# A change to a kernel

A Trainium2 kernel in raw Bass. Each change is traced through the code before it is run; then its result is given, and at the end why.

## The inputs

From the reference program:

~~~python
D_MODEL = 1024
BATCH = 1
SEQ = 512
DEPTH = 1
N_Q_HEADS = 16
N_KV_HEADS = 2
HEAD_DIM = 64
Q_PER_KV = N_Q_HEADS // N_KV_HEADS
WINDOW = 128
BLOCK = 128
ROPE_THETA = 500000.0
ROPE_DIM = HEAD_DIM // 4
ATTN_W = N_Q_HEADS * HEAD_DIM
KV_W = N_KV_HEADS * HEAD_DIM
CONV_CH = D_MODEL
CONV_WIDTH = 31
D_FF = 2816
PLE_DIM = 256
EPS = 1e-6
NEG_INF = -1e30
SPLIT_SIZES = (ATTN_W, KV_W, KV_W, 2 * CONV_CH, 2 * D_MODEL)
D_IN = sum(SPLIT_SIZES)
CHUNK = 64
MIX_WIDTH = D_MODEL
POOL_WIDTH = MIX_WIDTH // 2
POOL_WINDOWS = (2, 4, 8, 16)
POOL_GROUPS = len(POOL_WINDOWS)
POOL_GROUP_DIM = POOL_WIDTH // POOL_GROUPS
DN_WIDTH = MIX_WIDTH - POOL_WIDTH
DN_HEADS = 4
DN_HEAD_DIM = DN_WIDTH // DN_HEADS
CONV_K = 4
IN_COLS = POOL_WIDTH + 4 * DN_WIDTH + 2 * DN_HEADS
MEM_LEN = 256
XA_HEADS = 4
XA_HEAD_DIM = D_MODEL // XA_HEADS
D_FF_2 = 4 * D_MODEL
_drawn_inputs = setup_inputs
def setup_inputs(seed=0):
    out = dict(first_inputs(seed))
    for name, value in second_inputs(seed + 1).items():
        if name != "x":
            out[name + "_2"] = value
    return out
def setup_inputs(seed=0):
    import zlib
    import numpy as np
    out = dict(_drawn_inputs(seed))
    spreads = {}
    factors = {'q_norm': 8.0,
     'k_norm': 8.0,
     'sinks': 8.0,
     'dw_b': 4.417,
     'conv_ln_g': 2.899,
     'conv_ln_b': 8.0,
     'ffn2_norm': 2.922,
     'ple_gate_norm': 5.893,
     'a_log_2': 3.201,
     'dt_bias_2': 8.0,
     'dn_out_norm_g_2': 4.824,
     'norm_xattn_g_2': 8.0,
     'mem_norm_g_2': 8.0,
     'norm_mlp_g_2': 7.014}
    for name, (base, spread) in spreads.items():
        noise = np.random.default_rng([zlib.crc32(name.encode()), seed]).standard_normal(out[name].shape)
        drawn = base * np.exp(spread * noise) if base else spread * noise
        out[name] = __import__('jax').numpy.asarray(drawn.astype(out[name].dtype))
    for name, factor in factors.items():
        out[name] = (out[name] * factor).astype(out[name].dtype)
    return out
~~~

## The kernel

This version passes the check below. Parts that the changes do not touch are left out, as marked.

~~~python
import numpy as np
T, D = 512, 1024
EPS = 1e-6
NHEAD, NKV = 16, 2
DFF, DFF2, MEM = 2816, 4096, 256
DNH = 4
NEG = -1e30
def gain_layout():
    out, at = {}, 0
    for name, n in (("ffn1_norm", 8), ("mix_norm", 8), ("q_norm", 1), ("k_norm", 1), ("sinks", 16),
                    ("dw_w", 248), ("dw_b", 8), ("conv_ln_g", 8), ("conv_ln_b", 8), ("ffn2_norm", 8),
                    ("ple_norm", 8), ("ple_gate_norm", 8), ("norm_mix_g_2", 8), ("pool_scale_2", 4),
# ... lines 13 to 17 left out
def shape_constants():
# ... lines 19 to 35 left out
    mask = np.where((delta >= 0) & (delta < 128), np.float32(0.0), np.float32(NEG))
    inv = (np.float32(500000.0) ** (-np.arange(0, 16, 2, dtype=np.float32) / np.float32(16))).astype(np.float32)
    ang = (np.arange(T, dtype=np.float32)[None, :] * inv[:, None]).astype(np.float32)
    cos, sin = np.cos(ang), np.sin(ang)
    ct, st = np.ones((128, T), np.float32), np.zeros((128, T), np.float32)
    for i in range(128):
        if d[i] < 16:
            ct[i] = cos[d[i] % 8]
# ... lines 44 to 58 stand in the diff
        self.known = first.new if first else None
        self.new, self.sems = {}, {}
class Engine:
# ... lines 62 to 68 left out
    def tick(self, kind, *names, by=1):
        kind = f"{self.tag}_{kind}"
        self.count[kind] = self.count.get(kind, 0) + by
        for name in names:
            assert name not in self.book.new, name
            self.book.new[name] = kind, self.count[kind]
        return self.sem(kind), by
    def wait_ge(self, *name):
        if self.book.known is None:
            return
        kind, value = self.book.known[name]
        if self.met.get(kind, 0) < value:
            self.met[kind] = value
            self.e.wait_ge(self.sem(kind), value)
def build(nc, io, book, plan):
# ... lines 84 to 88 left out
    MUL, ADD, SUB = ALU.mult, ALU.add, ALU.subtract
    GL, GN = gain_layout()
    ctx = ExitStack()
    with ctx:
# ... lines 93 to 95 left out
        def at(name, off, shape, dt=F32):
            n = 2 if dt == BF16 else 4
            for s in shape[1:]:
                n *= s
            assert base + off + n <= limit, (name, base + off + n - limit)
            return nc.alloc_sbuf_tensor_at(name, shape, dt, offset=base + off)
# ... lines 102 to 109 left out
        RAWS, WS = 3, 3
        Hh, Hl = glob("Hh", [128, 8, T], F32R), glob("Hl", [128, 8, T], F32R)
        LOW = cursor[0]
        cursor[0] += 16384
        whi = [glob(f"whi{i}", [128, 1024], F32R) for i in range(WS)]
        wlo = [glob(f"wlo{i}", [128, 1024], F32R) for i in range(WS)]
        PB = cursor[0]
# ... lines 117 to 119 left out
        scr = [glob(f"scr{i}", [128, T]) for i in range(6)]
# ... lines 121 to 123 left out
        gains = glob("gains", [128, GN])
        small = glob("small", [128, 512])
        CB = cursor[0]
# ... lines 127 to 133 stand in the diff
        banks = [ctx.enter_context(nc.psum_tensor(f"ps{i}", [128, T], F32)) for i in range(8)]
        A_hi = {t: [at(f"{t}Ah0", LOW, [128, 8, T], F32R), at(f"{t}Ah1", PB + 16384, [128, 8, T], F32R)] for t in ("f1", "f2", "f3")}
# ... lines 136 to 155 left out
        ph, pl = at("ph", PB + 54272, [128, 2, T], F32R), at("pl", PB + 58368, [128, 2, T], F32R)
# ... lines 157 to 163 left out
            off[0] += n
            return at(name, off[0] - n, shape, dt)
# ... lines 166 to 171 stand in the diff
        vb = ph2("vb", [128, 4, 4, 128])
        aT = ph2("aT", [128, 4, 4, 128])
        rows = ph2("rows", [128, 2, T])
        o_up = off[0]
        up = ph2("up", [128, 4, 528])
# ... lines 177 to 182 stand in the diff
        off[0] = PB
        mh, ml = ph2("mh", [128, 8, MEM], F32R), ph2("ml", [128, 8, MEM], F32R)
# ... lines 185 to 204 left out
        pieces, ends, held_by, bank_of, starts_at = [], {}, {}, {}, [0]
# ... lines 206 to 217 left out
        def ps(key):
            return banks[bank_of[key]]
# ... lines 220 to 232 left out
        def tensor_program(pe):
            e = pe.e
            def take(key, pin=False):
                b = ring.pop(0)
                if not pin:
                    ring.append(b)
                bank_of[key] = b
                if b in held_by:
                    pe.wait_ge("free", held_by[b])
                held_by[b] = key
                return banks[b]
            def piece(name, row, nk, cols, width=128):
                i = len(pieces)
                pieces.append({"name": name, "row": row, "nk": nk, "cols": cols, "width": width, "n": nk * width, "at": starts_at[0]})
                starts_at[0] += 128 * nk * width
                h = whi[i % WS][:, :].rearrange("p (k c) -> p k c", c=width)
                lo = wlo[i % WS][:, :].rearrange("p (k c) -> p k c", c=width)
                return i, h, lo
            def gemm(key, name, row, nk, cols, xh, xl, xn, k0=0, n=T, part=None, pin=False):
# ... lines 252 to 255 left out
                while k < nk:
                    m = min(8, nk - k)
                    i, h, lo = piece(name, row + k, m, cols)
# ... lines 259 to 465 left out
            def conv4(i):
                gemm(("cv", i), "w_in_2", 0, 8, [(512 + 128 * i, 128)], Hh, Hl, "mix2")
            def other(what, i):
                gemm((what, i), "w_in_2", 0, 8, [({"pi": 0, "zg": 2048}[what] + 128 * i, 128)], Hh, Hl, "mix2")
# ... lines 470 to 472 left out
                    columns(("qk", i), scr[3 + i % 3], ps(("cols", "k" if i >= 4 else "q")), 4, 4 * (i % 4))
# ... lines 474 to 493 left out
            for b in range(4):
                sl = slice(128 * b, 128 * b + 128)
# ... lines 496 to 505 left out
            def chunk(h):
                bg = take(("bg", h))
                e.matmul(bg[:, :], cg[32:36, 32 + h:33 + h].to_broadcast([4, 128]), grow, start=True, stop=True).then_inc(*pe.tick("rows", ("bg", h)))
                bb = take(("bb", h))
                e.matmul(bb[:, :], cg[0:4, h:h + 1].to_broadcast([4, 128]), brow, start=True, stop=True).then_inc(*pe.tick("rows", ("bb", h)))
                kk, kq = take(("kk", h)), take(("kq", h))
                pe.wait_ge("qk", 4 + h)
                for blk in range(4):
                    sl, sq = slice(128 * blk, 128 * blk + 128), slice(4 + 128 * blk, 132 + 128 * blk)
                    ins = e.matmul(kk[:, sl], qkv[:, 4 + h, sq], qkv[:, 4 + h, sq], start=True, stop=True)
                ins.then_inc(*pe.tick("kk", ("kk", h)))
                pe.wait_ge("qk", h)
                for blk in range(4):
                    sl, sq = slice(128 * blk, 128 * blk + 128), slice(4 + 128 * blk, 132 + 128 * blk)
                    ins = e.matmul(kq[:, sl], qkv[:, 4 + h, sq], qkv[:, h, sq], start=True, stop=True)
                ins.then_inc(*pe.tick("kk", ("kq", h)))
# ... lines 522 to 527 left out
            chunk(1)
            conv4(9)
            chunk(2)
            chunk(3)
            conv4(10)
            def turned(key, h, src):
                b = take(key)
# ... lines 535 to 581 stand in the diff
                pe.wait_ge("whi", i_p)
                pe.wait_ge("hi", "pool", g)
                pe.wait_ge("lo", "pool", g)
                e.matmul(b[:, :], wp_h[:, g, :], Hh[:, g, :], start=True, stop=False)
                e.matmul(b[:, :], wp_h[:, g, :], Hl[:, g, :], start=False, stop=False)
# ... lines 587 to 596 stand in the diff
                ins.then_inc(*pe.tick("uw", ("u", h)))
                pe.wait_ge("kbg", h)
                for blk in range(4):
                    ins = e.matmul(c_[:, 128 * blk:128 * blk + 128], kbg[:, h, blk, :], TT[:, h, blk, :], start=True, stop=True)
                ins.then_inc(*pe.tick("uw", ("w", h)))
            def first_half(j):
                gemm(("w2", j), "w_out_2", 0, 4, [(128 * j, 128)], Yph, Ypl, "yp", part="first")
# ... lines 604 to 611 left out
            for c in range(4):
# ... lines 613 to 627 left out
                if c < 3:
                    b = take(("kv", c))
                    pe.wait_ge("kdec", 3)
# ... lines 631 to 639 stand in the diff
                    pe.wait_ge("qg", h)
                    pe.wait_ge("aT", h)
# ... lines 642 to 660 left out
            def v_x(half, between):
                two = [take(("xv", half, 0)), take(("xv", half, 1))]
                for m in range(4):
                    if m in between:
                        between[m]()
                    i, h, lo = piece("w_xv_2", 2 * m, 2, [(512 * half, 512)], 512)
                    for kk in range(2):
                        k = 2 * m + kk
                        for a in range(2):
                            mt = slice(128 * a, 128 * a + 128)
                            pe.wait_ge("whi", i)
                            e.matmul(two[a][:, :], mh[:, k, mt], h[:, kk, :], start=k == 0, stop=False)
                            e.matmul(two[a][:, :], ml[:, k, mt], h[:, kk, :], start=False, stop=False)
                            pe.wait_ge("wlo", i)
                            ins = e.matmul(two[a][:, :], mh[:, k, mt], lo[:, kk, :], start=False, stop=k == 7)
                    ins.then_inc(*pe.tick("gemm", ("piece", i), *([("gemm", ("xv", half))] if m == 3 else [])))
                ends["xv", half] = len(pieces)
            def scores_x(h):
                two = [take(("xs", h, 0)), take(("xs", h, 1))]
# ... lines 680 to 741 left out
            def weights(upto):
                for i in range(before.get("at", 0), min(upto, len(plan))):
                    c, r = plan[i], i % RAWS
                    if i >= RAWS:
                        sp.wait_ge("whi", i - RAWS)
                        if not is_early(i - RAWS):
                            sp.wait_ge("wlo", i - RAWS)
                    n = c["n"]
                    src = io["w"][c["at"]:c["at"] + 128 * n].rearrange("(p f) -> p f", p=128)
                    e.dma_start(raw[r][:, 0:n], src).then_inc(*sp.tick(f"raw{r}", ("raw", i), by=16))
                    if is_early(i):
                        sp.wait_ge("kept", i)
                        sp.wait_ge("piece", i - WS)
                        e.dma_start(wlo[i % WS][:, 0:n].bitcast(F32), early_at(i)).then_inc(*sp.tick(f"lo{i % WS}", ("wlo", i), by=16))
                    before["at"] = i + 1
# ... lines 757 to 797 left out
        def scalar_program(act):
            e = act.e
            before = {}
            def weights(upto):
                for i in range(before.get("at", 0), min(upto, len(plan))):
                    n = plan[i]["n"]
                    act.wait_ge("raw", i)
                    if i >= WS:
                        act.wait_ge("piece", i - WS)
                    e.copy(whi[i % WS][:, 0:n], raw[i % RAWS][:, 0:n]).then_inc(*act.tick("whi", ("whi", i)))
                    before["at"] = i + 1
            def after(key):
                weights(ends[key] + 2)
# ... lines 811 to 901 left out
                act.wait_ge("gemm", ("rope", tile))
# ... lines 903 to 1066 left out
                norm_tile("mix2", "norm_mix_g_2", j, x[:, j, :], Hh)
# ... lines 1068 to 1079 left out
            def conv4(i):
                s = scr[i % 3][:, :] if i < 8 else vb[:, i - 8, :, :].rearrange("p b c -> p (b c)")
                act.wait_ge("cv_c", i)
                e.activation(qkv[:, i, 4:516], s, AF.Silu).then_inc(*act.tick("silu", ("cv", i)))
# ... lines 1084 to 1115 left out
            e.activation(a2, a2, AF.Exp, scale=-1.0).then_inc(*act.tick("ab", ("ab2",)))
# ... lines 1117 to 1134 left out
            e.copy(tc[:, 0:16], ps("bt2")[:, 0:16]).then_inc(*act.tick("tc", ("tc0",), ("free", "bt2")))
            e.copy(tc[:, 16:48], ps("bt")[:, 0:32]).then_inc(*act.tick("tc", ("tc1",)))
# ... lines 1137 to 1142 left out
            flat = lambda t, h: t[:, h, :, :].rearrange("p b c -> p (b c)")
            def chunk(h):
# ... lines 1145 to 1151 left out
                e.activation(flat(Xm, h), flat(Xm, h), AF.Exp, scale=-1.0).then_inc(*act.tick("decay", ("decay", h)))
                e.activation(flat(Tm, h), ps(("bg", h))[:, :], AF.Exp).then_inc(*act.tick("decay", ("eg", h), ("free", ("bg", h))))
            def zgate(i):
                act.wait_ge("zg_r", i)
                e.activation(zt[:, i, :], zt[:, i, :], AF.Silu).then_inc(*act.tick("silu", ("z", i)))
            after(("pi", 3))
            chunk(0)
            after(("cv", 8))
            chunk(1)
            after(("cv", 9))
# ... lines 1162 to 1206 stand in the diff
                act.wait_ge("pl", 3)
                e.activation(scr[po[g]][:, :], ps(("po", g))[:, :], AF.Copy, scale=gcol("pool_scale_2", g)).then_inc(
# ... lines 1209 to 1225 stand in the diff
                act.wait_ge("o", c)
                if c >= 2:
                    act.wait_ge("cols", ("on", c - 2))
                e.activation(scr[c % 2][:, :], ps(("o", c))[:, :], AF.Square).then_inc(*act.tick("sq", ("on_sq", c)))
            def on_high(c):
                deviation(("on", c), 4, 1.0 / 128)
            def yd_high(c):
                act.wait_ge("on", c)
                names = [("hi", "yd", h) for h in range(4)] if c == 3 else []
                e.copy(Ydh[:, :, 128 * c:128 * c + 128], scr[4 + c % 2][:, :].rearrange("p (h c) -> p h c", h=4)).then_inc(*act.tick("hi", ("ydh", c), *names))
# ... lines 1236 to 1247 left out
            for j in range(8):
                after(("w2", j))
                act.wait_ge("x", "w2", j)
                if j == 0:
                    act.wait_ge("gemm", ("po", 3))
                    act.wait_ge("cols", "mix2")
                norm_tile("xq", "norm_xattn_g_2", j, x[:, j, :], Hh)
            def q_x(j):
# ... lines 1256 to 1258 left out
                e.copy(qx[:, j, :], ps(("xq", j))[:, :]).then_inc(*act.tick("qx", ("qx", j), ("free", ("xq", j))))
# ... lines 1260 to 1269 left out
            def turn_x(h):
                for mb in range(2):
# ... lines 1272 to 1274 left out
                    e.copy(PX[h % 2][:, mb, :], ps(("xt", h, mb))[:, :]).then_inc(*act.tick("PX", ("PX", h, mb), ("free", ("xt", h, mb))))
# ... lines 1276 to 1279 left out
            def v_x(half):
                act.wait_ge("gemm", ("xv", half))
                act.wait_ge("r", "mem")
                for a in range(2):
                    e.activation(vm[:, a, 512 * half:512 * half + 512], ps(("xv", half, a))[:, :], AF.Copy,
                                 scale=cols(("r", "mem"), 2)[:, a:a + 1]).then_inc(
# ... lines 1286 to 1353 left out
        def vector_program(dve):
            e = dve.e
            before = {}
            def weights(upto):
                for i in range(before.get("at", 0), min(upto, len(plan))):
                    n = plan[i]["n"]
                    h, src = whi[i % WS][:, 0:n], raw[i % RAWS][:, 0:n]
                    if not is_early(i):
                        dve.wait_ge("raw", i)
                        dve.wait_ge("whi", i)
                        if i >= WS:
                            dve.wait_ge("piece", i - WS)
                        e.tensor_tensor(wlo[i % WS][:, 0:n], src, h.bitcast(F32), SUB).then_inc(*dve.tick("wlo", ("wlo", i)))
                    before["at"] = i + 1
# ... lines 1368 to 1375 left out
            def after(key):
                weights(ends[key] + 2)
            def low(dst, src, hi, xn, k, *more):
                dve.wait_ge("hi", xn, k)
                e.tensor_tensor(dst, src, hi.bitcast(F32), SUB).then_inc(*dve.tick("lo", ("lo", xn, k), *more))
# ... lines 1381 to 1671 left out
                e.tensor_copy(eb[:, j, :], ps(("pl", j))[:, :]).then_inc(*dve.tick("eb", ("eb", j), ("free", ("pl", j))))
# ... lines 1673 to 1713 left out
                norm_tile("mix2", "norm_mix_g_2", j, x[:, j, :], Hh, Hl)
# ... lines 1715 to 1724 left out
            flat = lambda t, h: t[:, h, :, :].rearrange("p b c -> p (b c)")
            def conv4_in(i):
                dve.wait_ge("R", "mix2")
                dve.wait_ge("gemm", ("cv", i))
                times_R(qkv[:, i, 4:516], ps(("cv", i))[:, :], "cv", ("cv_r", i), ("free", ("cv", i)))
            def conv4(i):
                s = scr[i % 3][:, :] if i < 8 else flat(vb, i - 8)
                dve.wait_ge("cv_r", i)
                if i == 4:
                    dve.wait_ge("qkv0")
                for k in range(4):
                    src, wk = qkv[:, i, 1 + k:513 + k], gcol("conv_w_2", 4 * i + k)
                    if k == 0:
                        if i < 8 and i not in (4, 5, 6):
                            dve.wait_ge("cv", {7: 4, 0: 6, 1: 7, 2: 5, 3: 0}[i])
                        ins = e.tensor_scalar(s, src, wk, None, MUL)
                    else:
                        dve.wait_ge("cv_k", i, k - 1)
                        ins = e.scalar_tensor_tensor(out=s, in0=src, scalar=wk, in1=s, op0=MUL, op1=ADD)
                    ins.then_inc(*dve.tick("cv", ("cv_k", i, k), *([("cv_c", i)] if k == 3 else [])))
# ... lines 1745 to 1771 left out
            e.tensor_scalar(a1, zt[32:36, 2, :], dtb, None, ADD).then_inc(*dve.tick("ab", ("ab_a",)))
# ... lines 1773 to 1776 left out
            e.scalar_tensor_tensor(out=a1, in0=a1, scalar=0.0, in1=a2, op0=ALU.max, op1=ADD).then_inc(*dve.tick("ab", ("ab4",)))
# ... lines 1778 to 1781 left out
            for c in range(4):
                sl = slice(128 * c, 128 * c + 128)
# ... lines 1784 to 1787 left out
            e.tensor_tensor(dv, gv[:, :, 127:128].to_broadcast([4, 4, 128]), gv, SUB).then_inc(*dve.tick("ab", ("drow",)))
# ... lines 1789 to 1810 left out
            def tcol(what, h):
                a = {"beta": 0, "dec": 64, "beg": 80}[what]
# ... lines 1813 to 1884 stand in the diff
            def keys(h):
                dve.wait_ge("kt", 3)
                dve.wait_ge("beg")
                dve.wait_ge("vv", 3)
                e.tensor_tensor(kbg[:, h, :, :], p4(("kt", h)), tcol("beg", h), MUL).then_inc(*dve.tick("kbg", ("kbg", h)))
                e.tensor_tensor(kdec[:, h, :, :], p4(("kt", h)), tcol("dec", h), MUL).then_inc(*dve.tick("kbg", ("kdec", h), ("free", ("kt", h))))
# ... lines 1891 to 1894 left out
            chunk(0)
            after(("cv", 8))
            conv4_in(8)
            chunk(1)
            after(("cv", 9))
            conv4_in(9)
# ... lines 1901 to 1945 stand in the diff
            def pool_low(g):
                dve.wait_ge("po", g)
                low(Ypl[:, g, :], scr[(4, 5, 2, 3)[g]][:, :], Yph[:, g, :], "yp", g)
            def on_unit(c):
                s3 = scr[4 + c % 2][:, :].rearrange("p (h c) -> p h c", h=4)
                sl = slice(128 * c, 128 * c + 128)
# ... lines 1952 to 1960 left out
                e.tensor_tensor(scr[4 + c % 2][:, :], scr[4 + c % 2][:, :], ps(("R", ("on", c)))[:, :], MUL).then_inc(
# ... lines 1962 to 1965 left out
                e.tensor_tensor(Ydl[:, :, sl], s3, Ydh[:, :, sl].bitcast(F32), SUB).then_inc(*dve.tick("lo", ("ydl", c), *names))
            def new_state(c):
                cur, nxt = St[c % 2], St[(c + 1) % 2]
                dve.wait_ge("kv", c)
                if c == 0:
                    dve.wait_ge("lo", "pool", 3)
                    dve.wait_ge("hi", "pool", 3)
# ... lines 1973 to 1984 left out
            for c in range(1, 4):
# ... lines 1986 to 1988 left out
                e.tensor_tensor(vn[c % 2][:, :, :], u_[:, :, c, :], ps(("wS", c))[:, :].rearrange("p (h c) -> p h c", h=4), SUB).then_inc(
# ... lines 1990 to 2115 left out
        def pool_program(pool):
            e = pool.e
            pool.wait_ge("gemm", last_down("f1"))
            e.memset(upad[:, :, 0:32], 0.0).then_inc(*pool.tick("zero", ("up0",)))
            pool.wait_ge("gemm", ("pg", 7))
# ... lines 2121 to 2130 stand in the diff
            tensor_program(Engine(e, "pe", book, make))
        if plan is None:
            plan = pieces
        @block.sync
        def _(e):
            sync_program(Engine(e, "sp", book, make))
        @block.scalar
# ... lines 2138 to 2152 left out
def kernel(**inputs):
# ... lines 2154 to 2156 left out
    glob, c1, c2, mask = shape_constants()
# ... lines 2158 to 2178 left out
    weights = {n: a[n].reshape(-1, a[n].shape[-1]) for n in {c["name"] for c in plan}}
    weights["attn_proj"] = weights["attn_proj"].reshape(2, 8, 64, D).transpose(1, 0, 2, 3).reshape(D, D)
    w = []
    for c in plan:
        rows = weights[c["name"]][128 * c["row"]:128 * (c["row"] + c["nk"])]
        got = [np.zeros((rows.shape[0], n), np.float32) if f is None else rows[:, f:f + n] for f, n in c["cols"]]
        piece = got[0] if len(got) == 1 else np.concatenate(got, axis=1)
# ... lines 2186 to 2192 left out
~~~

## The check

Each version is built for the chip and then run in the instruction-level simulator with its race detector on. The run must end, and the outputs must be finite and agree with the reference within bounds. A version can fail by a data race, a semaphore race, a deadlock, NaN or inf, wrong values, a read of memory that it has not written, or a refusal by the build. The simulator fills memory that was never written with NaN and refuses most reads of bytes that still belong to an earlier tile. The race detector takes semaphore waits and drains, with what follows from them, as order. Queue order serves between TensorE's matmuls and transposes, except in the row-tile case below; on another engine it does not order a compute instruction's write after an earlier compute instruction's read, whatever the distance. It also counts as data races, when nothing orders them, two engines on one PSUM bank and 32-partition quadrant, reads included; two matmuls from different row tiles of one tiling mode into one bank and quadrant; and two Pool instructions in which different Q7 cores both read or both write the same 16 partitions, the cores being counted from each operand's start partition. A wait on an engine's compute instruction covers its earlier compute instructions. Most reads of SBUF or PSUM bytes last written under another tensor's name are refused, padding included.

## Change 1, to the kernel above

~~~diff
--- before.py
+++ after.py
@@ -44,15 +44,17 @@
             st[i] = -sin[d[i] % 8] if d[i] < 8 else sin[d[i] % 8]
     c1[:, 128:640] = ct
     c1[:, 640:1152] = st
-    c2 = np.zeros((128, 1088), np.float32)
+    c2 = np.zeros((128, 384), np.float32)
     j, i = np.arange(128)[:, None], np.arange(128)[None, :]
     c2[:, 0:128] = j <= i
-    for lv in range(7):
+    j, i = np.arange(128)[:, None] % 32, np.arange(32)[None, :]
+    for lv in range(5):
         s = 1 << lv
-        c2[:, 128 + 128 * lv:256 + 128 * lv] = ((j // (2 * s)) == (i // (2 * s))) & (j // s % 2 == 0) & (i // s % 2 == 1)
+        c2[:, 128 + 32 * lv:160 + 32 * lv] = ((j // (2 * s)) == (i // (2 * s))) & (j // s % 2 == 0) & (i // s % 2 == 1)
+    c2[:, 288:320] = j == i
     t = np.arange(16)
     for g, w in enumerate((2, 4, 8, 16)):
-        c2[:, 1024 + 16 * g:1040 + 16 * g] = (w / np.minimum(t + 1, w))[None, :]
+        c2[:, 320 + 16 * g:336 + 16 * g] = (w / np.minimum(t + 1, w))[None, :]
     return glob, c1, c2, mask
 class Book:
     def __init__(self, first):
@@ -127,7 +129,7 @@
         c1 = at("c1", CB, [128, 1152])
         maskB = at("maskB", CB + 4608, [128, 256], BF16)
         identB = at("identB", CB + 5120, [128, 128], BF16)
-        c2 = at("c2", CB, [128, 1088])
+        c2 = at("c2", CB, [128, 384])
         ident, ones, epsc = cg[:, 0:128], cg[:, 128:256], cg[:, 256:257]
         perm, ropeC, ropeS = c1[:, 0:128], c1[:, 128:640], c1[:, 640:1152]
         inclT = c2[:, 0:128]
@@ -166,6 +168,7 @@
         qkv = ph2("qkv", [128, 12, 516])
         zt = ph2("zt", [128, 4, T])
         Xm, LT = at("Xm", LOW, [128, 4, 4, 128]), at("LT", LOW + 8192, [128, 4, 4, 128])
+        XA = at("XA", LOW, [128, 16, 64])
         Tm = ph2("Tm", [128, 4, 4, 128])
         o_TT = off[0]
         TT = ph2("TT", [128, 4, 4, 128])
@@ -177,6 +180,12 @@
         St = [at(f"St{i}", o_up + 2048 * i, [128, 4, 128]) for i in range(2)]
         vn = [at(f"vn{i}", o_up + 4096 + 2048 * i, [128, 4, 128]) for i in range(2)]
         u_, wT = vb, Tm
+        blk32 = lambda t: t.rearrange("p (m c) -> p m c", c=32)
+        SL, TTs, Tms, Xs = (blk32(scr[i][:, :]) for i in range(4))
+        held = [Xs] + [blk32(Tm[:, i, :, :].rearrange("p b c -> p (b c)")) for i in range(4)]
+        LTm, TTm = (t.rearrange("p h b c -> p (h b) c") for t in (LT[:, :, :, :], TT[:, :, :, :]))
+        masks32 = lambda lv: c2[:, 128 + 32 * lv:160 + 32 * lv].unsqueeze(1).to_broadcast([128, 16, 32])
+        id32 = c2[:, 288:320].unsqueeze(1).to_broadcast([128, 16, 32])
         kbg, kdec = at("kbg", PB + 8 * 2064, [128, 4, 4, 128]), at("kdec", PB + 4 * 2064, [128, 4, 4, 128])
         Yph, Ypl = at("Yph", LOW, [128, 4, T], F32R), at("Ypl", o_TT, [128, 4, T], F32R)
         Ydh, Ydl = at("Ydh", LOW + 8192, [128, 4, T], F32R), at("Ydl", PB + 8 * 2064, [128, 4, T], F32R)
@@ -535,47 +544,89 @@
                 for blk in range(4):
                     ins = e.transpose(b[:, 128 * blk:128 * blk + 128], src(blk), ident)
                 ins.then_inc(*pe.tick("turn", key))
-            def level(lv, between=lambda: None):
-                for h in range(4):
-                    b = take(("ix", lv, h))
-                    pe.wait_ge("held", lv, h)
-                    pe.wait_ge("Tm", lv - 1, h)
-                    for blk in range(4):
-                        sl = slice(128 * blk, 128 * blk + 128)
-                        ins = e.matmul(b[:, sl], scr[h][:, sl], Tm[:, h, blk, :], start=True, stop=True)
-                    ins.then_inc(*pe.tick("inv", ("ix", lv, h)))
-                between()
-                for h in range(4):
-                    pe.wait_ge("Xm", lv, h)
-                    c_ = take(("itt", lv, h))
-                    for blk in range(4):
-                        ins = e.matmul(c_[:, 128 * blk:128 * blk + 128], Xm[:, h, blk, :], TT[:, h, blk, :], start=True, stop=True)
-                    ins.then_inc(*pe.tick("inv", ("itt", lv, h)))
-            def turn_T(lv):
-                for h in range(4):
-                    pe.wait_ge("TT", lv, h)
-                    turned(("tt", lv, h), h, lambda blk: TT[:, h, blk, :])
-            turn_T(0)
-            conv4(11)
-            level(1)
-            turn_T(1)
-            other("zg", 0)
-            level(2)
-            turn_T(2)
-            other("zg", 1)
-            level(3)
+            def begun(key, col):
+                take(key)
+                i, h, lo = piece("w_in_2", 0, 8, [(col, 128)])
+                ends[key] = len(pieces)
+                out = ps(key)[:, :]
+                def half(n):
+                    pe.wait_ge("whi", i)
+                    for k in range(4 * n, 4 * n + 4):
+                        pe.wait_ge("hi", "mix2", k)
+                        pe.wait_ge("lo", "mix2", k)
+                        e.matmul(out, h[:, k, :], Hh[:, k, :], start=k == 0, stop=False)
+                        e.matmul(out, h[:, k, :], Hl[:, k, :], start=False, stop=False)
+                        pe.wait_ge("wlo", i)
+                        ins = e.matmul(out, lo[:, k, :], Hh[:, k, :], start=False, stop=k == 7)
+                    if n:
+                        ins.then_inc(*pe.tick("gemm", ("piece", i), ("gemm", key)))
+                return half
+            def products32(key, left, right):
+                b = blk32(take(key)[:, :])
+                for m in range(16):
+                    for a in range(4):
+                        s = slice(32 * a, 32 * a + 32)
+                        ins = e.matmul(b[s, m, :], left[s, m, :], right[s, m, :], start=True, stop=True)
+                ins.then_inc(*pe.tick("inv", key))
+            def left_product(lv):
+                pe.wait_ge("held", lv)
+                pe.wait_ge("Tms", lv - 1)
+                products32(("ix", lv), held[lv], Tms)
+            def right_products(lv):
+                pe.wait_ge("Xs", lv)
+                pe.wait_ge("TTs", lv - 1)
+                products32(("it", lv), TTs, Xs)
+                products32(("itt", lv), Xs, TTs)
+            pe.wait_ge("held", 0)
+            products32(("t0",), held[0], id32)
+            other_half = begun(("cv", 11), 1920)
+            other_half(0)
+            left_product(1)
+            other_half(1)
+            right_products(1)
+            other_half = begun(("zg", 0), 2048)
+            other_half(0)
+            left_product(2)
+            other_half(1)
+            right_products(2)
+            other_half = begun(("zg", 1), 2176)
+            other_half(0)
             for h in range(4):
                 pe.wait_ge("cv", 8 + h)
                 turned(("vv", h), h, lambda blk: qkv[:, 8 + h, 4 + 128 * blk:132 + 128 * blk])
-            turn_T(3)
-            other("zg", 2)
-            level(4)
+            left_product(3)
+            other_half(1)
+            right_products(3)
+            other_half = begun(("zg", 2), 2304)
+            other_half(0)
             for h in range(4):
                 turned(("kt", h), h, lambda blk: qkv[:, 4 + h, 4 + 128 * blk:132 + 128 * blk])
-            turn_T(4)
-            other("zg", 3)
-            level(5)
-            turn_T(5)
+            left_product(4)
+            other_half(1)
+            right_products(4)
+            other_half = begun(("zg", 3), 2432)
+            other_half(0)
+            pe.wait_ge("Tms", 4)
+            for pr in range(2):
+                b = blk32(take(("ix5", pr))[:, :])
+                s, d = slice(64 * pr, 64 * pr + 32), slice(64 * pr + 32, 64 * pr + 64)
+                for m in range(16):
+                    ins = e.matmul(b[d, m, :], LTm[s, m, 64 * pr + 32:64 * pr + 64], Tms[s, m, :], start=True, stop=True)
+                ins.then_inc(*pe.tick("inv", ("ix5", pr)))
+            other_half(1)
+            b = blk32(take(("it5",))[:, :])
+            pe.wait_ge("TTs", 4)
+            pe.wait_ge("X5", 0)
+            for m in range(16):
+                ins = e.matmul(b[32:64, m, :], TTs[32:64, m, :], Xs[32:64, m, :], start=True, stop=True)
+            ins.then_inc(*pe.tick("inv", ("it5",)))
+            for pr in (1, 0):
+                b = blk32(take(("itt5", pr))[:, :])
+                s, d = slice(64 * pr, 64 * pr + 32), slice(64 * pr + 32, 64 * pr + 64)
+                pe.wait_ge("X5", pr)
+                for m in range(16):
+                    ins = e.matmul(b[s, m, :], Xs[d, m, :], TTs[d, m, :], start=True, stop=True)
+                ins.then_inc(*pe.tick("inv", ("itt5", pr)))
             i_p, wp_h, wp_l = piece("w_pool_2", 0, 4, [(0, 128)])
             def pool_out(g):
                 b = take(("po", g))
@@ -587,10 +638,29 @@
                 pe.wait_ge("wlo", i_p)
                 e.matmul(b[:, :], wp_l[:, g, :], Hh[:, g, :], start=False, stop=True).then_inc(
                     *pe.tick("gemm", ("gemm", ("po", g)), *([("piece", i_p)] if g == 3 else [])))
-            level(6, lambda: (pool_out(0), pool_out(1)))
+            pool_out(0)
+            pe.wait_ge("TA")
+            pe.wait_ge("TA5")
+            for half in range(2):
+                b = take(("ix6", half))[:, :].rearrange("p (m c) -> p m c", c=64)
+                for m in range(8):
+                    ins = e.matmul(b[64:128, m, :], LTm[0:64, 8 * half + m, 64:128], XA[0:64, 8 * half + m, :], start=True, stop=True)
+                ins.then_inc(*pe.tick("inv", ("ix6", half)))
+            pool_out(1)
+            pe.wait_ge("TTd")
+            pe.wait_ge("TT5", 1)
+            for half in range(2):
+                b = take(("itt6", half))[:, :].rearrange("p (m c) -> p m c", c=64)
+                pe.wait_ge("X6", half)
+                for m in range(8):
+                    ins = e.matmul(b[0:64, m, :], XA[64:128, 8 * half + m, :], TTm[64:128, 8 * half + m, 64:128], start=True, stop=True)
+                ins.then_inc(*pe.tick("inv", ("itt6", half)))
+            pool_out(2)
+            pool_out(3)
+            pe.wait_ge("TT5", 0)
             for h in range(4):
                 b, c_ = take(("u", h)), take(("w", h))
-                pe.wait_ge("TT", 6, h)
+                pe.wait_ge("TT6", h // 2)
                 pe.wait_ge("vb", h)
                 for blk in range(4):
                     ins = e.matmul(b[:, 128 * blk:128 * blk + 128], TT[:, h, blk, :], vb[:, h, blk, :], start=True, stop=True)
@@ -631,9 +701,6 @@
                     for h in range(4):
                         ins = e.matmul(b[:, 128 * h:128 * h + 128], kdec[:, h, c, :], new(h), start=True, stop=True)
                     ins.then_inc(*pe.tick("rule", ("kv", c)))
-                if c == 0:
-                    pool_out(2)
-                    pool_out(3)
                 o = take(("o", c))
                 for h in range(4):
                     oo = o[:, 128 * h:128 * h + 128]
@@ -1162,45 +1229,45 @@
             chunk(2)
             chunk(3)
             after(("cv", 10))
-            def turn_T(lv):
-                for h in range(4):
-                    act.wait_ge("tt", lv, h)
-                    if lv == 0:
-                        act.wait_ge("qg", h)
-                    e.copy(flat(Tm, h), ps(("tt", lv, h))[:, :]).then_inc(*act.tick("Tm", ("Tm", lv, h), ("free", ("tt", lv, h))))
-            def level(lv):
-                for h in range(4):
-                    act.wait_ge("ix", lv, h)
-                    if lv >= 2:
-                        act.wait_ge("itt", lv - 1, h)
-                    e.copy(flat(Xm, h), ps(("ix", lv, h))[:, :]).then_inc(*act.tick("Xm", ("Xm", lv, h), ("free", ("ix", lv, h))))
-            turn_T(0)
+            def left32(lv):
+                act.wait_ge("ix", lv)
+                e.copy(Xs, blk32(ps(("ix", lv))[:, :])).then_inc(*act.tick("Xm", ("Xs", lv), ("free", ("ix", lv))))
+            left32(1)
             after(("cv", 11))
-            level(1)
-            turn_T(1)
+            conv4(8)
+            conv4(9)
+            left32(2)
             after(("zg", 0))
-            level(2)
-            turn_T(2)
+            conv4(10)
+            conv4(11)
+            left32(3)
             after(("zg", 1))
-            for i in range(8, 12):
-                conv4(i)
-            level(3)
-            turn_T(3)
+            zgate(0)
+            left32(4)
             after(("zg", 2))
-            level(4)
-            turn_T(4)
-            after(("zg", 3))
-            for i in range(4):
-                zgate(i)
-            level(5)
-            weights(ends["zg", 3] + 2)
-            for g in range(4):
+            zgate(1)
+            act.wait_ge("ix5", 0)
+            e.copy(Xs[32:64, :, :], blk32(ps(("ix5", 0))[32:64, :])).then_inc(*act.tick("Xm", ("X5", 0), ("free", ("ix5", 0))))
+            zgate(2)
+            act.wait_ge("it5")
+            act.wait_ge("TA")
+            e.activation(XA[32:64, :, 0:32], blk32(ps(("it5",))[32:64, :]), AF.Copy, scale=-1.0).then_inc(*act.tick("Xm", ("TA5",), ("free", ("it5",))))
+            def pool_parts(g):
                 act.wait_ge("pl", g)
                 if g == 0:
                     act.wait_ge("gemm", ("zg", 3))
                 high(Hh[:, g, :], up[:, g, 16:528], "pool", g)
-            turn_T(5)
-            level(6)
+            pool_parts(0)
+            pool_parts(1)
+            act.wait_ge("ix6", 0)
+            e.copy(XA[64:128, 0:8, :], ps(("ix6", 0))[64:128, :].rearrange("p (m c) -> p m c", c=64)).then_inc(*act.tick("Xm", ("X6", 0), ("free", ("ix6", 0))))
+            pool_parts(2)
+            pool_parts(3)
+            act.wait_ge("itt6", 0)
+            e.activation(TTm[0:64, 0:8, 64:128], ps(("itt6", 0))[0:64, :].rearrange("p (m c) -> p m c", c=64), AF.Copy, scale=-1.0).then_inc(
+                *act.tick("Xm", ("TT6", 0), ("free", ("itt6", 0))))
+            zgate(3)
+            weights(ends["zg", 3] + 2)
             po = (4, 5, 2, 3)
             def pool_out(g):
                 act.wait_ge("gemm", ("po", g))
@@ -1209,17 +1276,14 @@
                     *act.tick("po", ("po", g), ("free", ("po", g))))
             def pool_high(g):
                 act.wait_ge("po", g)
-                act.wait_ge("w", 3)
+                act.wait_ge("itt6", 1)
                 high(Yph[:, g, :], scr[po[g]][:, :], "yp", g)
-            pool_out(0)
-            pool_out(1)
+            for g in range(4):
+                pool_out(g)
             for h in range(4):
                 act.wait_ge("u", h)
                 e.copy(flat(u_, h), ps(("u", h))[:, :]).then_inc(*act.tick("u", ("u_", h), ("free", ("u", h))))
-            pool_high(0)
-            pool_high(1)
-            for g in (2, 3):
-                pool_out(g)
+            for g in range(4):
                 pool_high(g)
             weights(ends["w2", 0, "first"] + 1)
             def on_square(c):
@@ -1813,72 +1877,37 @@
                 return tc[:, a:a + 16].rearrange("p (b h) -> p b h", h=4)[:, :, h].unsqueeze(2).to_broadcast([128, 4, 128])
             p4 = lambda key: ps(key)[:, :].rearrange("p (b c) -> p b c", b=4)
             eglast = cols("eglast", 16)
-            idb = ident.unsqueeze(1).to_broadcast([128, 4, 128])
-            def block(lv, h):
-                m = c2[:, 128 + 128 * lv:256 + 128 * lv].unsqueeze(1).to_broadcast([128, 4, 128])
-                if lv:
-                    if lv >= 2:
-                        dve.wait_ge("ix", lv - 1, h)
-                    else:
-                        dve.wait_ge("TT", 0, h)
-                else:
-                    dve.wait_ge("L", h)
-                    dve.wait_ge("cv", 3)
-                    dve.wait_ge("cols", ("qk", 3))
-                e.tensor_tensor(scr[h][:, :].rearrange("p (b c) -> p b c", b=4), LT[:, h, :, :], m, MUL).then_inc(*dve.tick("held", ("held", lv, h)))
             def chunk(h):
                 dt_, eg, L3, a3 = flat(Xm, h), flat(Tm, h), flat(LT, h), flat(aT, h)
                 dve.wait_ge("eg", h)
                 e.tensor_copy(eglast[:, 4 * h:4 * h + 4], eg.rearrange("p (c t) -> p c t", t=128)[:, :, 127]).then_inc(*dve.tick("decay", ("el", h)))
                 dve.wait_ge("kk", h)
                 e.tensor_tensor(L3, dt_, ps(("kk", h))[:, :], MUL).then_inc(*dve.tick("chunk", ("L0", h), ("free", ("kk", h))))
-                dve.wait_ge("kq", h)
-                e.tensor_tensor(a3, dt_, ps(("kq", h))[:, :], MUL).then_inc(*dve.tick("chunk", ("a0", h), ("free", ("kq", h))))
                 dve.wait_ge("bb", h)
                 dve.wait_ge("L0", h)
                 e.tensor_tensor(L3, L3, ps(("bb", h))[:, :], MUL).then_inc(*dve.tick("chunk", ("L", h), ("free", ("bb", h))))
-                if h == 0:
-                    dve.wait_ge("ld", "c2")
-                block(0, h)
+                dve.wait_ge("kq", h)
+                e.tensor_tensor(a3, dt_, ps(("kq", h))[:, :], MUL).then_inc(*dve.tick("chunk", ("a0", h), ("free", ("kq", h))))
                 e.tensor_tensor(qkv[:, h, 4:516], qkv[:, h, 4:516], eg, MUL).then_inc(*dve.tick("chunk", ("qg", h)))
-                dve.wait_ge("held", 0, h)
-                e.tensor_tensor(TT[:, h, :, :], idb, scr[h][:, :].rearrange("p (b c) -> p b c", b=4), SUB).then_inc(*dve.tick("TT", ("TT", 0, h)))
-                block(1, h)
+            def first32():
+                dve.wait_ge("SL", 3)
+                dve.wait_ge("cols", ("qk", 3))
+                e.tensor_tensor(held[0], SL, masks32(0), MUL).then_inc(*dve.tick("held", ("held", 0)))
+                dve.wait_ge("held", 0)
+                e.tensor_tensor(TTs, id32, held[0], SUB).then_inc(*dve.tick("TT", ("TTs", 0)))
+            def first_Tms():
+                dve.wait_ge("t0")
+                e.tensor_tensor(Tms, id32, blk32(ps(("t0",))[:, :]), SUB).then_inc(*dve.tick("TT", ("Tms", 0), ("free", ("t0",))))
             def zgate(i):
                 dve.wait_ge("gemm", ("zg", i))
                 times_R(zt[:, i, :], ps(("zg", i))[:, :], "zg", ("zg_r", i), ("free", ("zg", i)), *([("R_done", "mix2")] if i == 3 else []))
             def level(lv):
-                for h in range(4):
-                    dve.wait_ge("itt", lv, h)
-                    if lv >= 2:
-                        dve.wait_ge("tt", lv - 1, h)
-                    dve.wait_ge("TT", lv - 1, h)
-                    e.tensor_tensor(TT[:, h, :, :], TT[:, h, :, :], ps(("itt", lv, h))[:, :].rearrange("p (b c) -> p b c", b=4), SUB).then_inc(
-                        *dve.tick("TT", ("TT", lv, h), ("free", ("itt", lv, h))))
-            def blocks_of(lv):
-                for h in range(4):
-                    block(lv, h)
-            def pool(g):
-                w = 2 << g
-                two, sh = (scr[4], scr[5]), 1
-                for lv in range(g + 1):
-                    s, p = two[lv % 2], two[(lv + 1) % 2]
-                    if lv == 0:
-                        dve.wait_ge("pi_r", g)
-                        dve.wait_ge("up1")
-                        if g:
-                            dve.wait_ge("pl", g - 1)
-                        e.tensor_tensor(s[:, :], up[:, g, 16:528], up[:, g, 15:527], ADD).then_inc(*dve.tick("pool", ("pool", g, lv)))
-                    else:
-                        dve.wait_ge("pool", g, lv - 1)
-                        e.tensor_tensor(s[:, sh:T], p[:, sh:T], p[:, 0:T - sh], ADD)
-                        e.tensor_copy(s[:, 0:sh], p[:, 0:sh]).then_inc(*dve.tick("pool", ("pool", g, lv)))
-                    sh *= 2
-                s = two[g % 2]
-                dve.wait_ge("pool", g, g)
-                e.tensor_tensor(s[:, 0:16], s[:, 0:16], c2[:, 1024 + 16 * g:1040 + 16 * g], MUL).then_inc(*dve.tick("pool", ("pool_c", g)))
-                dve.wait_ge("pool_c", g)
-                e.scalar_tensor_tensor(out=up[:, g, 16:528], in0=s[:, :], scalar=1.0 / w, in1=up[:, g, 16:528], op0=MUL, op1=SUB).then_inc(*dve.tick("pool", ("pl", g)))
+                dve.wait_ge("it", lv)
+                dve.wait_ge("Tms", lv - 1)
+                e.tensor_tensor(Tms, Tms, blk32(ps(("it", lv))[:, :]), SUB).then_inc(*dve.tick("TT", ("Tms", lv), ("free", ("it", lv))))
+                dve.wait_ge("itt", lv)
+                dve.wait_ge("TTs", lv - 1)
+                e.tensor_tensor(TTs, TTs, blk32(ps(("itt", lv))[:, :]), SUB).then_inc(*dve.tick("TT", ("TTs", lv), ("free", ("itt", lv))))
             def values(h):
                 dve.wait_ge("vv", h)
                 e.tensor_tensor(vb[:, h, :, :], p4(("vv", h)), tcol("beta", h), MUL).then_inc(*dve.tick("vb", ("vb", h), ("free", ("vv", h))))
@@ -1901,45 +1930,53 @@
             chunk(2)
             chunk(3)
             after(("cv", 10))
+            first32()
             conv4_in(10)
-            after(("cv", 11))
-            conv4_in(11)
+            first_Tms()
             conv4(8)
             conv4(9)
             level(1)
-            blocks_of(2)
-            after(("zg", 0))
-            zgate(0)
+            after(("cv", 11))
+            conv4_in(11)
             conv4(10)
             conv4(11)
             level(2)
-            blocks_of(3)
+            after(("zg", 0))
+            zgate(0)
+            for h in range(4):
+                values(h)
+            level(3)
             after(("zg", 1))
             zgate(1)
-            pool(0)
-            pool(1)
-            level(3)
-            blocks_of(4)
             for h in range(4):
-                values(h)
+                keys(h)
+            level(4)
             after(("zg", 2))
             zgate(2)
-            pool(2)
-            level(4)
-            blocks_of(5)
-            for h in range(4):
-                keys(h)
-            after(("zg", 3))
+            dve.wait_ge("ix5", 1)
+            e.tensor_copy(Xs[96:128, :, :], blk32(ps(("ix5", 1))[96:128, :])).then_inc(*dve.tick("Xm", ("X5", 1), ("free", ("ix5", 1))))
             zgate(3)
-            pool(3)
-            level(5)
-            blocks_of(6)
-            for g in range(4):
+            def pool_parts(g):
                 if g == 0:
                     dve.wait_ge("gemm", ("zg", 3))
                 low(Hl[:, g, :], up[:, g, 16:528], Hh[:, g, :], "pool", g)
+            dve.wait_ge("TTz")
+            for pr in (1, 0):
+                s = slice(64 * pr, 64 * pr + 32)
+                dve.wait_ge("itt5", pr)
+                e.tensor_scalar(TTm[s, :, 64 * pr + 32:64 * pr + 64], blk32(ps(("itt5", pr))[s, :]), -1.0, None, MUL).then_inc(
+                    *dve.tick("TT", ("TT5", pr), ("free", ("itt5", pr))))
+            weights(ends["zg", 3] + 1)
+            pool_parts(0)
+            pool_parts(1)
+            dve.wait_ge("ix6", 1)
+            e.tensor_copy(XA[64:128, 8:16, :], ps(("ix6", 1))[64:128, :].rearrange("p (m c) -> p m c", c=64)).then_inc(*dve.tick("Xm", ("X6", 1), ("free", ("ix6", 1))))
+            pool_parts(2)
+            pool_parts(3)
+            dve.wait_ge("itt6", 1)
+            e.tensor_scalar(TTm[0:64, 8:16, 64:128], ps(("itt6", 1))[0:64, :].rearrange("p (m c) -> p m c", c=64), -1.0, None, MUL).then_inc(
+                *dve.tick("TT", ("TT6", 1), ("free", ("itt6", 1))))
             weights(ends["zg", 3] + 2)
-            level(6)
             for h in range(4):
                 dve.wait_ge("w", h)
                 e.tensor_copy(flat(wT, h), ps(("w", h))[:, :]).then_inc(*dve.tick("wT", ("wT", h), ("free", ("w", h))))
@@ -2121,10 +2158,74 @@
             pool.wait_ge("x", "pg", 7)
             e.memset(qkv[:, :, 0:4], 0.0).then_inc(*pool.tick("zero", ("qkv0",)))
             e.memset(up[:, :, 0:16], 0.0).then_inc(*pool.tick("zero", ("up1",)))
+            e.memset(TT[:, :, :, :], 0.0).then_inc(*pool.tick("zero", ("TTz",)))
             pool.wait_ge("ld", "c2")
+            def window(g):
+                w = 2 << g
+                two, sh = (scr[4], scr[5]), 1
+                for lv in range(g + 1):
+                    s, p = two[lv % 2], two[(lv + 1) % 2]
+                    if lv == 0:
+                        pool.wait_ge("pi_r", g)
+                        if g:
+                            pool.wait_ge("pl", g - 1)
+                        else:
+                            pool.wait_ge("up1")
+                            pool.wait_ge("cols", ("qk", 2))
+                            pool.wait_ge("cols", ("qk", 1))
+                        e.tensor_tensor(s[:, :], up[:, g, 16:528], up[:, g, 15:527], ADD).then_inc(*pool.tick("pool", ("pool", g, lv)))
+                    else:
+                        pool.wait_ge("pool", g, lv - 1)
+                        e.tensor_tensor(s[:, sh:T], p[:, sh:T], p[:, 0:T - sh], ADD)
+                        e.tensor_copy(s[:, 0:sh], p[:, 0:sh]).then_inc(*pool.tick("pool", ("pool", g, lv)))
+                    sh *= 2
+                s = two[g % 2]
+                pool.wait_ge("pool", g, g)
+                e.tensor_tensor(s[:, 0:16], s[:, 0:16], c2[:, 320 + 16 * g:336 + 16 * g], MUL).then_inc(*pool.tick("pool", ("pool_c", g)))
+                pool.wait_ge("pool_c", g)
+                e.tensor_scalar(s[:, :], s[:, :], 1.0 / w, None, MUL).then_inc(*pool.tick("pool", ("pool_w", g)))
+                pool.wait_ge("pool_w", g)
+                e.tensor_tensor(up[:, g, 16:528], s[:, :], up[:, g, 16:528], SUB).then_inc(*pool.tick("pool", ("pl", g)))
+            def diagonal(h):
+                pool.wait_ge("L", h)
+                pool.wait_ge("cv", 3)
+                pool.wait_ge("pl", 1 if h < 2 else 2)
+                for a in range(4):
+                    s = slice(32 * a, 32 * a + 32)
+                    e.tensor_copy(SL[s, 4 * h:4 * h + 4, :], LT[s, h, :, s]).then_inc(*pool.tick("SL", ("SL", h, a), *([("SL", h)] if a == 3 else [])))
+            def part(lv):
+                pool.wait_ge("SL", 3)
+                pool.wait_ge("qg", lv - 1)
+                e.tensor_tensor(held[lv], SL, masks32(lv), MUL).then_inc(*pool.tick("held", ("held", lv)))
+            window(0)
+            window(1)
+            diagonal(0)
+            diagonal(1)
+            pool.wait_ge("SL", 1)
+            window(2)
+            diagonal(2)
+            diagonal(3)
+            part(1)
+            part(2)
+            pool.wait_ge("a0", 3)
+            pool.wait_ge("held", 2)
+            e.memset(XA[0:32, :, 32:64], 0.0).then_inc(*pool.tick("zero", ("XAz",)))
+            pool.wait_ge("XAz")
+            part(3)
+            part(4)
             for h in range(4):
                 pool.wait_ge("a0", h)
                 e.tensor_tensor(aT[:, h, :, :], aT[:, h, :, :], inclT.unsqueeze(1).to_broadcast([128, 4, 128]), MUL).then_inc(*pool.tick("aT", ("aT", h)))
+            window(3)
+            pool.wait_ge("Tms", 4)
+            pool.wait_ge("pl", 3)
+            e.tensor_copy(XA[0:32, :, 0:32], Tms[0:32, :, :]).then_inc(*pool.tick("TA", ("TA", 0)))
+            e.tensor_copy(XA[32:64, :, 32:64], Tms[32:64, :, :]).then_inc(*pool.tick("TA", ("TA",)))
+            pool.wait_ge("TTs", 4)
+            pool.wait_ge("TTz")
+            for a in (2, 3, 0, 1):
+                s = slice(32 * a, 32 * a + 32)
+                e.tensor_copy(TTm[s, :, s], TTs[s, :, :]).then_inc(*pool.tick("TTd", ("TTd", a), *([("TTd",)] if a == 1 else [])))
         block = ctx.enter_context(nc.Block())
         @block.tensor
         def _(e):
~~~

### Trace

1. Hunks in order.
- `c2` shrinks to 384 columns: inclT 0:128, five 32-wide masks 128:288, id32 288:320, pool corrections 320:384.
- `XA` [128,16,64] is laid at LOW, over Xm heads 0 and 1. Views: SL, TTs, Tms, Xs = scr0..3; `held` = Xs plus the four heads of Tm; LTm, TTm.
- TensorE: 128-wide levels become 32-block products (`t0`, ix/it/itt 1 to 4), then ix5, it5, itt5, ix6, itt6. `begun` splits a gemm in two. pool_out(2), pool_out(3) move earlier.
- ScalarE: `left32`, X5 0, TA5, X6 0, TT6 0; pool_high waits `itt6 1`, not `w 3`.
- VectorE: chunk reordered; first32, first_Tms, level, X5 1, TT5, X6 1, TT6 1. Windows are removed.
- Pool: TT memset, windows, diagonals, masked parts, TA and TTd copies.

2. c2. Mask 4 ends at 288, id32 at 320, the last correction at 384. The removed `dve.wait_ge("ld", "c2")`: first32 waits `("SL", 3)`, and Pool waited `("ld", "c2")` before any diagonal. Covered.

3. Is the algebra right? ix = held^T Tms, it = TTs^T Xs, itt = Xs^T TTs, both subtracted: the old recurrence on 32-blocks. ix5 = LTm[s, m, d]^T Tms[s] = L·T0, on partitions d. it5 = T1·L·T0, negated into XA[32:64, :, 0:32]. itt5 is its transpose, negated into TT rows s, columns d. ix6 and itt6 repeat this on 64-blocks. Half 0 holds m 0..7, that is h 0 and 1, agreeing with `pe.wait_ge("TT6", h // 2)`. The begun columns 1920, 2048, 2176, 2304, 2432 equal 512+128·11 and 2048+128i.

4. Do row tiles collide in PSUM? In products32 row tile a writes only `b[s, m, :]`, quadrant a. ix5 pr=0 reads rows 0:32 and writes quadrant 1; pr=1 has another bank, as have both halves of ix6 and itt6. No quadrant of a bank receives two row tiles under one key, and reuse passes through `free`. start=True clears bits, not data (the Trainium skill, PSUM), so blocks sharing a quadrant keep their values.

5. scr handovers. SL: the diagonal waits `("cv", 3)`, after ScalarE's reads of scr0..2; VectorE reaches scr1 and scr2 through `("SL", 3)`. scr3: `("cols", ("qk", 3))`. Does left32(1) overwrite held[0] while VectorE's TTs op still reads it? ix1 followed PE's wait on `("Tms", 0)`, a later tick of the same kind as TTs 0. left32(lv) waits ix lv, issued after itt lv-1 read Xs. X5 1 on VectorE follows ix5, which follows itt4 and hence Xs 4.

6. Tm and Xm. part(lv) overwrites head lv-1 of Tm after `("qg", lv - 1)`, the last VectorE read there (`el` comes earlier). XAz waits `("a0", 3)`, behind every L0 and a0 read of Xm. XA[0:64] is then wholly written under its own name: TA 0, XAz, TA, TA5. TA5 waits TA; ix6 waits both. XA[64:128] is written by X6 only, before itt6.

7. TT. The memset sits behind `("x", "pg", 7)`, together with up and qkv. TT5 waits `TTz`; TTd waits it too. itt6 reads TTm[64:128, :, 64:128] after TTd and TT5 1. u and w read all of TT after TT5 0 and TT6. The zero remainder is real data, not unwritten memory. VectorE copies wT after `w`, before Ypl can replace TT.

8. Pool cores. The Trainium skill (GPSIMD) says Pool instructions are no barrier between cores. A diagonal slice from partition 32 runs on cores 0 and 1, whereas a full window uses 2 and 3 there. Transitions: window(1) to diagonal, `("pl", 1)`; diagonal(1) to window(2), `pool.wait_ge("SL", 1)`; window(2) to diagonal, `("pl", 2)`; diagonal(3) to part, `("SL", 3)`; window(3) to TA, `("pl", 3)`. TA and TTd follow each other with cores 0 and 1 alone. Consecutive slices share cores, so nothing overlaps. Inside a window the scratch pair alternates behind `pool` ticks, and window(0) waits for qk 1 and 2, the last column reads of scr4 and scr5.

9. Can the bank ring lock? Number the takes: t0 1, cv11 2, ix1 3, it1 4, itt1 5, zg0 6, ix2 7, it2 8, itt2 9, zg1 10, vv 11..14, ix3 15, it3 16, itt3 17, zg2 18, kt 19..22, ix4 23, it4 24, itt4 25. VectorE frees zg1 in zgate(1), after level(3), which waits itt3. With eight banks itt3 takes itt2's bank, already freed by level(2); with seven it would take zg1's and lock. The same distance holds at itt4 against zg2. Is a bank pinned here? times_R reads a PSUM gemm, and a VectorE instruction may take only one PSUM tensor, so R for mix2 should lie in SBUF; its end mark is `R_done`, not `free`. The pin calls are left out, so ring length eight is likely but unproved.

10. The rest of the ring at eight: zg2 waits zg1, freed by zgate(1) after level(3); kt waits vv, freed by values before level(3); ix5 0 waits kt0; ix6 1 waits zg3, freed before TT5; u0 waits po0, freed by ScalarE after TT6 0; w3 waits po3, freed before u_. All advance.

11. Weights. after(cv10) fills zg0; each later `after` adds one. The piece three back is always finished by then. after(zg2) includes w_pool, so dropping after(zg3) costs nothing, and `weights(ends["zg", 3] + 2)` adds only the next piece, needing zg2.

12. Crossed waits at the end. ScalarE: X5 0, zgate(2), TA5 (TA comes from Pool after window(3) and Tms 4, neither waiting on TA5), then pool_parts 0 and 1. PE: itt5, po0, ix6, po1, itt6. VectorE frees itt5 before its pool_parts, X6 1 follows parts 0 and 1, and po1 needs only those. No cycle.

13. Late overwrites. pool_high now writes Yph over XA after `itt6 1`, the last PE read of XA and LT. pool_out(2) and pool_out(3) write scr2 and scr3 after their po gemms, issued after PE waited TA and finished itt5. St and vn over up still wait hi and lo pool 3. kbg over qkv 8..11 waits `("vv", 3)`; values over vb follow vv, which waited the silu reads.

14. Legality. Pool touches SBUF only, and its fused op was split into tensor_scalar and tensor_tensor. Start partitions 32, 64 and 96 match their extents, and each VectorE op reads at most one PSUM tensor.

15. Weighing: no certain fault was met. The riskiest new access is the Pool switch between 32-partition slices and full windows, closed by `pool.wait_ge("SL", 1)` and the `pl` waits. The remaining doubt is the ring length in step 9; a pinned bank would deadlock. A pass is expected.

Verdict before the run: it passes the check (chance of passing: 70 in 100).

### Result

The version passed the check. It also gave the right result on a Trainium2 chip.

## Why change 1 passed

A near version failed with a data race:

~~~text
RaceCondition: Serialization hazard (Pool instruction with Q7 core 2 reading SBUF partitions 32-47 then Pool instruction with Q7 core 0 reading SBUF partitions 32-47): the earlier instruction is Pool instruction #19 and engine Pool is only synchronized with Pool instructions through #18 when the current instruction issues; two Q7 cores both reading, or both writing, the same 16 SBUF partitions at the same time can corrupt data and hang the Pool engine (seen on trn2 hardware). Make the Pool engine wait for the earlier instruction's completion before it issues the current one.
Earlier instruction:
[cut]
~~~

From that version to this one (the hunks that bear on the fault; 3 others are left out):

~~~diff
--- before.py
+++ after.py
@@ -2193,8 +2190,8 @@
                 pool.wait_ge("L", h)
                 pool.wait_ge("cv", 3)
+                pool.wait_ge("pl", 1 if h < 2 else 2)
                 for a in range(4):
                     s = slice(32 * a, 32 * a + 32)
-                    ins = e.tensor_copy(SL[s, 4 * h:4 * h + 4, :], LT[s, h, :, s])
-                ins.then_inc(*pool.tick("SL", ("SL", h)))
+                    e.tensor_copy(SL[s, 4 * h:4 * h + 4, :], LT[s, h, :, s]).then_inc(*pool.tick("SL", ("SL", h, a), *([("SL", h)] if a == 3 else [])))
             def part(lv):
                 pool.wait_ge("SL", 3)
@@ -2205,4 +2202,5 @@
             diagonal(0)
             diagonal(1)
+            pool.wait_ge("SL", 1)
             window(2)
             diagonal(2)
@@ -2219,5 +2219,6 @@
             window(3)
             pool.wait_ge("Tms", 4)
-            e.tensor_copy(XA[0:32, :, 0:32], Tms[0:32, :, :])
+            pool.wait_ge("pl", 3)
+            e.tensor_copy(XA[0:32, :, 0:32], Tms[0:32, :, :]).then_inc(*pool.tick("TA", ("TA", 0)))
             e.tensor_copy(XA[32:64, :, 32:64], Tms[32:64, :, :]).then_inc(*pool.tick("TA", ("TA",)))
             pool.wait_ge("TTs", 4)
~~~

The change moves the windows to Pool and adds copies on 32-partition slices beside full-width instructions. The message and the check give the rule. In a Pool compute instruction cores count from the operand's start partition, so a full operand has core 2 on partitions 32-47 while `LT[s, h, :, s]` with `a = 1` has core 0 there. Two different cores both reading, or both writing, the same partitions must be separated by a wait or an explicit drain; the GPSIMD page agrees that consecutive Pool instructions are no barrier.

The weakest place is a window's last `e.tensor_tensor(up[:, g, 16:528], s[:, :], up[:, g, 16:528], SUB)` followed by a diagonal. That instruction waits `("pool_w", g)`, its predecessor, which matches "only synchronized ... through #18". The message cuts off the later instruction, so the likely pair is window(1)'s subtraction and diagonal(0)'s second copy. Printed compute instructions put that subtraction at 14, so the number 19 does not settle it.

`pool.wait_ge("pl", 1 if h < 2 else 2)`, absent from the near version, closes this. `pool.wait_ge("SL", 1)` guards the return to window(2), `pool.wait_ge("SL", 3)` in `part` the return to full width, and `pool.wait_ge("pl", 3)` the step from window(3) to the `XA` copies. What each alone would cause is not run.

The trace in hindsight. Step 8 decided it: it places a slice from partition 32 on cores 0 and 1 against 2 and 3 for a full window, then closes every switch by a line. That is the near version's hazard, and step 15 names it as the riskiest access.

Step 13 is loose in one clause: `itt6` reads `XA` and `TTm` but not `LT`, whose last printed PE read is `ix6`, issued before `itt6 1`, so the order it claims stands. The recount in step 9 holds: `itt3` is take 17, which reuses take 9 (`itt2`) with eight banks and take 10 (`zg1`) with seven. Step 9 rested on left-out pin calls. Seven banks would lock, since `zgate(1)` comes after `level(3)`, so the pass settles that doubt.

To carry over. When work on Pool mixes full-width operands with slices that start at partition 32, 64 or 96, check that a completion wait or an explicit drain stands at each switch where different cores, counted from the start partition, both read or both write the same partitions.
